# A change to a kernel

A Trainium2 kernel in Tile. Each change is traced through the code before it is run; then its result is given, and at the end why.

## The inputs

From the reference program:

~~~python
D_MODEL = 1024
BATCH = 1
SEQ = 1024
DEPTH = 1
N_MIXERS = 2
EPS = 1e-6
ATT_Q_HEADS = 16
ATT_KV_HEADS = 4
ATT_GROUP = ATT_Q_HEADS // ATT_KV_HEADS
ATT_HEAD_DIM = 64
WINDOW = 128
ATT_BLOCK = 128
REL_BUCKETS = 32
REL_MAX_DIST = 128
RET_HEADS = 4
RET_QK_DIM = D_MODEL // RET_HEADS
RET_V_DIM = 2 * RET_QK_DIM
RET_CHUNK = 128
ROPE_BASE = 10000.0
FFN_HIDDEN = -(-8 * D_MODEL // (3 * 256)) * 256
CHUNK = 64
N_MOD = 6
M_HEADS = 4
M_QK_DIM = 128
M_V_DIM = 256
M_QK_WIDTH = M_HEADS * M_QK_DIM
M_V_WIDTH = M_HEADS * M_V_DIM
CONV_WIDTH = 4
A_HEADS = 8
Q_LORA = 384
KV_LORA = 256
QK_NOPE = 128
QK_ROPE = 64
V_HEAD = 128
A_V_WIDTH = A_HEADS * V_HEAD
ROPE_THETA = 10000.0
Q_BLOCK = 128
N_BRANCHES = 2
IN_SIZES = (M_QK_WIDTH, M_QK_WIDTH, M_V_WIDTH, M_V_WIDTH, M_HEADS, M_HEADS,
            Q_LORA, KV_LORA, QK_ROPE, N_BRANCHES * D_MODEL)
D_IN = sum(IN_SIZES)
IN_SPLIT_POINTS = tuple(sum(IN_SIZES[:i + 1]) for i in range(len(IN_SIZES) - 1))
N_GROUPS = 4
def setup_inputs(seed=0):
    out = dict(first_inputs(seed))
    for name, value in second_inputs(seed + 1).items():
        if name != "x":
            out[name + "_2"] = value
    return out
def setup_inputs(seed=0):
    import zlib
    import numpy as np
    out = dict(_drawn_inputs(seed))
    spreads = {}
    factors = {'att_sink': 64.0,
     'mix_norm_pre': 3.931,
     'mix_norm_post': 2.864,
     'ffn_norm_pre': 2.675,
     'ffn_norm_post': 3.423,
     'mod_b_2': 3.458,
     'norm1_g_2': 8.0,
     'conv_b_2': 8.0,
     'igate_b_2': 64.0,
     'fgate_b_2': 7.545,
     'q_norm_g_2': 8.0,
     'kv_norm_g_2': 8.0,
     'w_uq_2': 3.751,
     'norm2_g_2': 5.39,
     'b_group_2': 7.762,
     'b_router_2': 8.0,
     'final_norm_g_2': 7.517}
    for name, (base, spread) in spreads.items():
        noise = np.random.default_rng([zlib.crc32(name.encode()), seed]).standard_normal(out[name].shape)
        drawn = base * np.exp(spread * noise) if base else spread * noise
        out[name] = __import__('jax').numpy.asarray(drawn.astype(out[name].dtype))
    for name, factor in factors.items():
        out[name] = (out[name] * factor).astype(out[name].dtype)
    return out
~~~

## The kernel

This version passes the check below. Parts that the changes do not touch are left out, as marked.

~~~python
import math
from contextlib import ExitStack
import numpy as np
import concourse.bass as bass
import concourse.tile as tile
from concourse import mybir
from concourse._compat import with_exitstack
F32 = mybir.dt.float32
F32R = mybir.dt.float32r
I32 = mybir.dt.int32
AF = mybir.ActivationFunctionType
OP = mybir.AluOpType
PSUM = bass.MemoryType.PSUM
DRAM = bass.MemoryType.DRAM
S = 1024
D = 1024
NT = 8
# ... lines 18 to 22 left out
def row_bcast(src, n, parts=128, offset=0):
    return bass.AP(tensor=src.tensor, offset=src.offset + offset, ap=[[0, parts], [1, n]])
class Kernel:
# ... lines 26 to 29 left out
        self.const = self.ctx.enter_context(self.tc.tile_pool(name="const", bufs=1))
        c = self.const
        self.ident = c.tile([128, 128], F32, name="ident")
        nc.gpsimd.memset(self.ident, 1.0)
        nc.gpsimd.affine_select(self.ident, self.ident, pattern=[[1, 128]], compare_op=OP.is_equal,
                                fill=0.0, base=0, channel_multiplier=-1)
        self.dram = self.ctx.enter_context(self.tc.tile_pool(name="dram", bufs=1, space=DRAM))
    def pools(self):
        tc, ctx = self.tc, self.ctx
        self.big = ctx.enter_context(tc.tile_pool(name="big", bufs=1))
        self.TL = self.region(3, "TL", F32R)
        self.Y = self.region(1, "Y")
        self.small = ctx.enter_context(tc.tile_pool(name="small", bufs=3))
        self.wp = ctx.enter_context(tc.tile_pool(name="wp", bufs=1))
        self.raw_bufs, self.hl_bufs = 3, 3
        self.k2p = ctx.enter_context(tc.tile_pool(name="k2p", bufs=1))
        self.ps = ctx.enter_context(tc.tile_pool(name="ps", bufs=1, space=PSUM))
    def k4(self, shape, name, dt=F32):
        return self.arena.tile(shape, dt, name=name, tag="k4", bufs=self.k4_bufs)
# ... lines 49 to 52 left out
    def k2(self, shape, name, dt=F32):
        return self.k2p.tile(shape, dt, name=name, tag="k2", bufs=4)
    def h2(self, shape, name, dt=F32):
        return self.arena.tile(shape, dt, name=name, tag="h2", bufs=8)
    def vx(self, shape, name, dt=F32):
        return self.arena.tile(shape, dt, name=name, tag="vx", bufs=4)
    def region(self, r, name, dt=F32):
        return self.big.tile([128, 8, S], dt, name=name, tag=f"R{r}")
    def pmm(self, shape=(128, 512)):
        return self.ps.tile(list(shape), F32, name="mm", tag="mm", bufs=3)
    def ptp(self, shape=(128, 512)):
        return self.ps.tile(list(shape), F32, name="pt", tag="tp", bufs=2)
    def pss(self, shape=(128, 512)):
        return self.ps.tile(list(shape), F32, name="pss", tag="s", bufs=3)
    def pany(self, shape=(128, 512)):
        self.flip = not getattr(self, "flip", False)
        return self.pmm(shape) if self.flip else self.pss(shape)
    def sm(self, name, n):
        return self.small.tile([128, 4], F32, name=name)[:, 0:n]
    def rstd(self, ss, n, scale):
        nc = self.nc
        ms = self.sm("ms", n)
        nc.vector.tensor_scalar(ms, ss, scale, EPS, op0=OP.mult, op1=OP.add)
        y = self.sm("rs", n)
        nc.vector.tensor_scalar(y.bitcast(I32), ms.bitcast(I32), -0.5, 1597463007.0, op0=OP.mult, op1=OP.add)
        t = self.sm("rt", n)
        u = self.sm("ru", n)
        def msyy():
            if n == 1:
                nc.vector.scalar_tensor_tensor(t, y, ms, y, op0=OP.mult, op1=OP.mult)
            else:
                nc.vector.tensor_tensor(t, y, ms, op=OP.mult)
                nc.vector.tensor_tensor(t, t, y, op=OP.mult)
        msyy()
        nc.vector.tensor_scalar(u, t, 0.375, -1.25, op0=OP.mult, op1=OP.add)
        nc.vector.tensor_tensor(u, u, t, op=OP.mult)
        nc.vector.scalar_tensor_tensor(y, u, 1.875, y, op0=OP.add, op1=OP.mult)
        msyy()
        nc.vector.tensor_scalar(t, t, -0.5, 1.5, op0=OP.mult, op1=OP.add)
        nc.vector.tensor_tensor(y, y, t, op=OP.mult)
        return y
    def silu_col(self, cvec, name):
        nc = self.nc
        r = self.k2([8, 128], "crow")
        nc.sync.dma_start(r, cvec.rearrange("o (k p) -> (o k) p", p=128))
        ps = self.ptp()
        nc.tensor.transpose(ps[:, 0:8], r, self.ident[0:8, 0:8])
        out = self.const.tile([128, 8], F32, name=name)
        nc.scalar.activation(out, ps[:, 0:8], AF.Silu)
        return out
    def mod_rows(self, w, j, ccol, out, offset):
        nc = self.nc
        ps = self.pss()
# ... lines 106 to 113 left out
        pt = self.ptp((128, 2, 128))
# ... lines 115 to 118 left out
    def sumsq(self, src, junk):
        nc = self.nc
        ss = self.sm("ss", 1)
        nc.scalar.activation(junk, src, AF.Square, accum_out=ss)
        return ss
    def split(self, h, l, src, engine=None):
        self.nc.scalar.activation(h, src, AF.Copy)
        (engine or self.nc.vector).tensor_tensor(l, src, f32(h), op=OP.subtract)
    def half_to_T(self, half, B):
        nc = self.nc
        for k in range(8):
            ps = self.ptp()
            for i in range(4):
                nc.tensor.transpose(ps[:, i * 128:(i + 1) * 128],
                                    self.Y[:, half * 4 + i, k * 128:(k + 1) * 128], self.ident)
            s = slice(half * 512, half * 512 + 512)
            nc.scalar.activation(self.TH[:, k, s], ps, AF.Identity, bias=B[:, k:k + 1])
            nc.vector.scalar_tensor_tensor(self.TL[:, k, s], ps, B[:, k:k + 1], f32(self.TH[:, k, s]),
                                           op0=OP.add, op1=OP.subtract)
    def raw_unit(self, src, shape=(2, 512)):
        nc = self.nc
        raw = self.wp.tile([128, 1024], F32, name="raw", bufs=self.raw_bufs)
        if not isinstance(src, list):
            src = [src]
        n0 = 0
        raw_v = raw if shape is None else raw[:, :shape[0] * shape[1]].rearrange("p (a b) -> p a b", a=shape[0])
        for s in src:
            if len(src) == 1:
                nc.sync.dma_start(raw_v, s)
            else:
                w = s.shape[-1]
                nc.sync.dma_start(raw_v[:, :, n0:n0 + w], s)
                n0 += w
        return raw
    def wunit(self, src, shape=None, k4=False, dst=None, raw=None):
        n = 1024 if shape is None else shape[0] * shape[1]
        raw = (self.raw_unit(src, shape) if raw is None else raw)[:, :n]
        if dst is not None:
            h, l = dst
        elif k4:
            h, l = self.k4([128, 1024], "uh", F32R), self.k4([128, 1024], "ul", F32R)
        else:
            h = self.wp.tile([128, 1024], F32R, name="wh", bufs=self.hl_bufs)
            l = self.wp.tile([128, 1024], F32R, name="wl", bufs=self.hl_bufs)
        h, l = h[:, :n], l[:, :n]
        self.split(h, l, raw)
        if shape is not None:
            h = h.rearrange("p (a b) -> p a b", a=shape[0])
            l = l.rearrange("p (a b) -> p a b", a=shape[0])
        return h, l
    def mm3(self, ps, triples):
        nc = self.nc
        n = len(triples)
        for i, (ah, al, bh, bl) in enumerate(triples):
            nc.tensor.matmul(ps, ah, bh, start=i == 0, stop=False)
            nc.tensor.matmul(ps, ah, bl, start=False, stop=False)
            nc.tensor.matmul(ps, al, bh, start=False, stop=i == n - 1)
# ... lines 176 to 184 left out
    def all_mods(self, *groups):
        for g in groups:
            yield from self.mod_steps(*g)
    def mod_steps(self, m, cc, vectors, late=0, wl=False):
# ... lines 189 to 193 left out
                raw = self.wp.tile([128, 1024], F32, name="raw", bufs=self.raw_bufs)
# ... lines 195 to 220 left out
        ps = self.ptp()
# ... lines 222 to 225 left out
    def block1_attention(self):
        nc, tc, a = self.nc, self.tc, self.a
        TL, Y = self.TL, self.Y
        ada_w, ada_b = a["ada_w"], a["ada_b"]
        x = a["x"]
        with ExitStack() as ctx:
            at = self.const
            wq = a["att_w_qkv"]
            def wcols(c0, n):
                return wq[0, :, c0:c0 + n].rearrange("(k p) m -> p k m", p=128)
# ... lines 236 to 313 left out
            def project(g, kvu, order, QW=None):
                KH, KL = self.k4([128, S], "KH", F32R), self.k4([128, S], "KL", F32R)
                V = self.arena.tile([128, NT, 64], F32, name="V", tag="v", bufs=2)
                Q = [[None] * 4 for _ in range(2)]
                G[g] = (KH, KL, V, Q)
                for u, half in order:
# ... lines 320 to 324 left out
                    if u is None:
# ... lines 326 to 331 left out
                        if QW is None:
                            QW = q_units(g)
# ... lines 334 to 400 left out
            G = {}
            self.r, self.suffix = {}, {"ada": "", "mod": "_2"}
            mods = self.mod_steps("ada", self.cc, (("G1", 2, (0.0, "mix_norm_post")), ("A2", 4, (1.0, "ffn_norm_pre")),
                                                   ("B2", 3, None)))
# ... lines 405 to 440 left out
    def wo_unit(self, nh, k, dst=None, raw=None):
        return self.wunit(self.wo_src(nh, k), (2, 512), dst=dst, raw=raw)
    def out_proj(self, i, nh, units):
        TH, TL = self.TH, self.TL
        s = slice(i * 128, i * 128 + 128)
        ps = self.pmm()
# ... lines 447 to 449 left out
    def out_proj_first(self):
        units = [self.wo_unit(0, k) for k in range(0, 6, 2)]
        units.append(self.wo_unit(0, 6, [self.k4([128, D], n, F32R) for n in ("uh", "ul")]))
# ... lines 453 to 459 left out
    def residual_norm(self, i, G, A, xin, xout, xt):
# ... lines 461 to 463 left out
        G, A = view(G), view(A)
# ... lines 465 to 474 left out
        nc.vector.scalar_tensor_tensor(Yi, xt, r, A, op0=OP.mult, op1=OP.mult)
        yield
    def xt_slot(self, i, last=False):
        if last:
            raw, t4 = i % 5 > 2, self.k4 if i % 5 == 2 else self.vx
        else:
            raw, t4 = i % 2, self.k4
        t = self.wp.tile([128, D], F32, name="xt", tag="raw", bufs=self.raw_bufs) if raw else t4([128, D], "xt")
        return t.rearrange("p (a b) -> p a b", a=2)
    def norms(self, make):
        live = []
        for i in range(NT):
            live.append(make(i))
            for t in live[:-4:-1]:
                next(t, None)
            yield
        for t in live[:-3:-1]:
            next(t)
        yield
        next(live[-1])
        yield
    def bcast(self, row, name):
# ... lines 497 to 503 stand in the diff
        T3h, T3l = two(self.vx, "t3h"), two(self.vx, "t3l")
        T2h, T2l, T4h, T4l = [two(self.k4, n) for n in ("t2h", "t2l", "t4h", "t4l")]
        a, b = slice(0, 512), slice(512, 1024)
        cut = lambda t: [t[k // 2][:, k % 2] for k in range(4)]
        self.T = T = {"00": ([TH[:, k, a] for k in range(4)], [TL[:, k, a] for k in range(4)]),
                      "10": ([TH[:, 4 + k, a] for k in range(4)], [TL[:, 4 + k, a] for k in range(4)]),
                      "11": ([TH[:, 4 + k, b] for k in range(4)], [TL[:, 4 + k, b] for k in range(4)]),
                      "t1": ([TH[:, k, b] for k in range(4)], [TL[:, k, b] for k in range(4)]),
# ... lines 512 to 516 left out
        def low(n, k, t):
            self.split(T[n][0][k], T[n][1][k], t)
        for k in range(4):
            B0, B1 = B[:, k:k + 1], B[:, 4 + k:5 + k]
            t1, t3 = self.k2([128, 512], "t1"), self.k2([128, 512], "t3")
            t2, t4 = self.h2([128, 512], "t2"), self.h2([128, 512], "t4")
# ... lines 523 to 528 stand in the diff
            nc.scalar.activation(h, p11, AF.Identity, bias=B1)
            V.scalar_tensor_tensor(t2, p11, B1, t1, op0=OP.add, op1=OP.subtract)
            low("t1", k, t1)
            V.tensor_tensor(t3, t2, x00, op=OP.subtract)
            low("t3", k, t3)
            V.scalar_tensor_tensor(t4, p10, B1, t2, op0=OP.add, op1=OP.subtract)
            low("t2", k, t2)
# ... lines 536 to 538 left out
    def left_sums(self, raw, w, s):
        V = self.nc.vector
        a0, a1 = raw[0][:, 0:512], raw[0][:, 512:1024]
        b0, b1 = raw[1][:, 0:512], raw[1][:, 512:1024]
        self.split(w[0], w[1], b1)
        V.tensor_tensor(b1, b0, b1, op=OP.add)
        yield
        V.tensor_tensor(b0, a0, b0, op=OP.subtract)
        V.tensor_tensor(a0, b1, a0, op=OP.subtract)
        yield
        self.split(s[2], s[3], raw[1])
        yield
        V.tensor_tensor(a1, a1, a0, op=OP.subtract)
        self.split(s[0], s[1], raw[0])
        yield
    def left_parts(self, w):
        cut = lambda h, l, n: ([h[:, n * 512 + k * 128:n * 512 + k * 128 + 128] for k in range(4)],
                               [l[:, n * 512 + k * 128:n * 512 + k * 128 + 128] for k in range(4)])
        parts = {"a11": cut(w[0], w[1], 0), "a12": cut(w[0], w[1], 1)}
        if len(w) > 2:
            parts.update(a22=cut(w[2], w[3], 0), s2=cut(w[4], w[5], 0), s4=cut(w[4], w[5], 1),
                         s3=cut(w[6], w[7], 0), s1=cut(w[6], w[7], 1))
        return parts
    def product(self, ps, a, b):
        nc = self.nc
        for k in range(4):
            (ah, al), (bh, bl) = (a[0][k], a[1][k]), (b[0][k], b[1][k])
# ... lines 566 to 571 stand in the diff
        TH, TL, Y = self.TH, self.TL, self.Y
        w_in, w_out = a["ffn_w_in"], a["ffn_w_out"]
        NH = 22
        G1, A2 = self.bcast(self.r["G1"], "G1"), self.bcast(self.r["A2"], "A2")
        B2 = self.load_cols(self.const, self.r["B2"], "B2")
        x1 = self.dram.tile([S, D], F32, name="x1")
        units = [self.wo_unit(1, 0, [self.k4([128, D], n, F32R) for n in ("uh", "ul")], self.wo_raw[0]),
# ... lines 579 to 581 left out
        rows = lambda i: slice(i * 128, i * 128 + 128)
        norms = self.norms(lambda i: self.residual_norm(i, G1, A2, a["x"][0, rows(i), :], x1[rows(i), :],
                                                        self.xt_slot(i)))
        for i in range(NT):
            self.out_proj(i, 1, units)
            next(norms)
            if i == 6:
# ... lines 589 to 715 stand in the diff
        def unit(j, dst):
            U[j] = dst
            self.split(*dst, self.raw_unit(w_out[0, j * 128:(j + 1) * 128, :], None))
        for j in range(5, 8):
            unit(j, wpt())
        OH, OL = self.region(2, "OH", F32R), self.region(3, "OL", F32R)
        for j in range(5):
            unit(j, (OH[:, j], OL[:, j]))
        Y = self.Y = self.region(1, "Y")
# ... lines 725 to 735 left out
        for at, (c, i) in enumerate(todo):
# ... lines 737 to 740 left out
            if (c, i) == (1, 7):
                G2, A3 = self.bcast(self.r["G2"], "G2"), self.bcast(self.r["A3"], "A3")
                B3 = self.load_cols(self.const, self.r["B3"], "B3")
# ... lines 744 to 771 left out
            if c < 2:
                for _ in range(2):
                    next(mods, None)
            else:
                if i == 0:
                    TH, TL = self.TH, self.TL = self.region(2, "TH", F32R), self.region(3, "TL", F32R)
                    norms = self.norms(lambda i: self.residual_norm(
                        i, G2, A3, x1[rows(i), :], self.x2[rows(i), :], self.xt_slot(i, True)))
# ... lines 780 to 795 stand in the diff
        out = []
        nk = self.a[w].shape[1] // 128
        for u, k in enumerate(range(0, nk, per)):
            m = min(per, nk - k)
            src = self.a[w][0, k * 128:(k + m) * 128, c0:c0 + n].rearrange("(k p) m -> p k m", p=128)
            h, l = self.wunit(src, (m, n), k4=u >= k4_from,
                              dst=None if dst is None else (dst[:, 2 * u], dst[:, 2 * u + 1]))
            out += [(h[:, j], l[:, j]) for j in range(m)]
        return out
    def token_rows(self, ps, i, units):
        s = slice(i * 128, i * 128 + 128)
        self.mm3(ps, [(self.TH[:, k, s], self.TL[:, k, s], units[k][0], units[k][1]) for k in range(8)])
    def col_rows(self, ps, half, u):
        s = slice(half * 512, half * 512 + 512)
        self.mm3(ps, [(u[0][:, k], u[1][:, k], self.TH[:, k, s], self.TL[:, k, s]) for k in range(8)])
# ... lines 811 to 826 stand in the diff
            nc.vector.scalar_tensor_tensor(o[:, d:], x[:, :S - d], cw[:, j * 8 + m:j * 8 + m + 1], o[:, d:],
# ... lines 828 to 901 stand in the diff
        shp = [128, heads, 64]
        hs = [128, heads, 32]
        nc.vector.tensor_tensor(tv[:, :, 0:32], xv[:, :, 32:64], cs[:, 1, i, None, 0:32].to_broadcast(hs), op=OP.mult)
# ... lines 905 to 907 left out
    def gate_rows(self):
        nc, tc = self.nc, self.tc
        LI, T1 = self.LI, self.FG
        T2, T3, T4 = self.vx([4, S], "T2"), self.vx([4, S], "T3"), self.vx([4, S], "T4")
        V = nc.vector
        V.scalar_tensor_tensor(T2, T1, -1.0, T1, op0=OP.mult, op1=OP.max)
        nc.scalar.activation(T2, T2, AF.Exp, scale=-1.0)
        V.tensor_scalar(T3, T2, 1.0, None, op0=OP.add)
        nc.scalar.activation(T4, T3, AF.Ln)
        V.scalar_tensor_tensor(T2, T3, -1.0, T2, op0=OP.add, op1=OP.subtract)
        nc.scalar.activation(T3, T4, AF.Exp, scale=-1.0)
        V.tensor_tensor(T2, T2, T3, op=OP.mult)
        V.tensor_tensor(T4, T4, T2, op=OP.subtract)
        V.scalar_tensor_tensor(T1, T1, 0.0, T4, op0=OP.min, op1=OP.subtract)
        nc.gpsimd.memset(T3, 1.0)
        nc.gpsimd.memset(T3[:, 0:S:128], 0.0)
        V.tensor_tensor_scan(T2, T3, T1, 0.0, op0=OP.mult, op1=OP.add)
        V.tensor_tensor(LI, LI, T2, op=OP.subtract)
        nc.gpsimd.memset(T3, 0.0)
        V.tensor_copy(T3[:, 128:S:128], T2[:, 127:S - 128:128])
        V.tensor_tensor_scan(T4, T3, LI, 0.0, op0=OP.add, op1=OP.max)
# ... lines 929 to 931 left out
        V.tensor_tensor(T1, T2, T4, op=OP.add)
        nc.scalar.activation(T1, T1, AF.Exp, scale=-1.0)
# ... lines 934 to 940 left out
        ps = self.ptp((128, 8, 2, 4))
# ... lines 942 to 947 left out
    def mlstm(self):
        nc, tc = self.nc, self.tc
        V = nc.vector
        qs = 128.0 ** -0.5
        R = self.region(1, "ML")
# ... lines 953 to 956 left out
        C = self.vx([128, 4, 258], "C")
        vh, vl, Ch, Cl = [self.k4([128, 4, 258], n, F32R) for n in ("vh", "vl", "Ch", "Cl")]
        SDp, qwp, kwp = [self.k4([128, 2, 4, 128], n, F32R) for n in ("SDp", "qwp", "kwp")]
        for c in range(8):
# ... lines 961 to 969 stand in the diff
            nc.gpsimd.memset(v[:, :, 256:257], 1.0)
            nc.gpsimd.memset(v[:, :, 257:258], 0.0)
            nc.sync.dma_start(v[:, :, 0:256], self.vd[s, :].rearrange("p (h d) -> p h d", h=4))
            self.split(vh, vl, v)
            Dm = self.h2([128, 4, 128], "Dm")
            nc.gpsimd.tensor_tensor(Dm, bc[:, 0:4], causal[:, None, :].to_broadcast([128, 4, 128]), op=OP.add)
# ... lines 976 to 995 left out
            for h in range(4):
                pn = self.pany((128, 258))
                terms = [(SDp[:, 0, h], SDp[:, 1, h], vh[:, h], vl[:, h])]
                if c > 0:
                    terms.append((qwp[:, 0, h], qwp[:, 1, h], Ch[:, h], Cl[:, h]))
                self.mm3(pn, terms)
                rd = self.small.tile([128, 1], F32, name="rd")
# ... lines 1003 to 1010 stand in the diff
                for h in range(4):
                    pC = self.pany((128, 258))
                    self.mm3(pC, [(kwp[:, 0, h], kwp[:, 1, h], vh[:, h], vl[:, h])])
                    if c == 0:
                        V.tensor_copy(C[:, h], pC)
                    else:
                        V.scalar_tensor_tensor(C[:, h], C[:, h], bc[:, 4 + h, 127:128], pC, op0=OP.mult, op1=OP.add)
                self.split(Ch, Cl, C)
            yield
    def block2_mixer(self, dbg=None):
# ... lines 1021 to 1036 stand in the diff
        self.tmd = self.dram.tile([8, 128, S], F32, name="tmd")
        for half in range(2):
            ys = []
            for i in range(4 * half, 4 * half + 4):
                y = self.k4([128, D], "yt")
                nc.sync.dma_start(y, self.ymd[i * 128:(i + 1) * 128, :])
                ys.append(y)
            s = slice(half * 512, half * 512 + 512)
            for k in range(8):
# ... lines 1046 to 1052 stand in the diff
            for half in range(2):
                next(latents, None)
                s = slice(half * 512, half * 512 + 512)
                g = self.h2([128, 512], "g")
                nc.sync.dma_start(g, self.gd[m, :, s])
                nc.scalar.activation(g, g, AF.Sigmoid)
                ps = self.pany()
# ... lines 1060 to 1062 left out
    def latents(self):
# ... lines 1064 to 1069 left out
        for half in range(2):
# ... lines 1071 to 1096 left out
        units = []
# ... lines 1098 to 1102 left out
        for half in range(2):
# ... lines 1104 to 1128 left out
        V = nc.vector
        scale = 192.0 ** -0.5
# ... lines 1131 to 1133 left out
        pair = {}
# ... lines 1135 to 1232 left out
        for _ in project(0):
# ... lines 1234 to 1249 left out
    def merge(self, dbg=None):
# ... lines 1251 to 1254 left out
        MH = self.MH = self.region(2, "MH", F32R)
        Gm, A4 = self.k4([128, D], "Gm"), self.k4([128, D], "A4r")
        u3 = [self.k4([128, 1024], n, F32R) for n in ("uh", "ul")]
        ML = self.ML = [f([128, S], "mgl", F32R) for f in [self.vx] * 4 + [self.k4] * 4]
# ... lines 1259 to 1278 left out
        B4 = [self.k2([128, 512], "B4r") for _ in range(2)]
        for name, dst in (("A4", [A4[:, 0:512], A4[:, 512:1024]]), ("B4", B4)):
# ... lines 1281 to 1286 left out
        self.A4, self.B4 = [self.load_cols(self.const, self.r[n], n) for n in ("A4", "B4")]
        wr = self.router_setup()
        units = []
        for nh in range(2):
# ... lines 1291 to 1326 left out
        nc, a, const = self.nc, self.a, self.const
# ... lines 1328 to 1336 left out
        ps = self.pss((128, 36))
        for k in range(8):
            nc.tensor.matmul(ps, self.B4[:, k:k + 1].to_broadcast([128, 128]), wr[:, k], start=k == 0, stop=k == 7)
        nc.vector.tensor_tensor(self.rbias, self.rbias, ps, op=OP.add)
# ... lines 1341 to 1361 left out
    def route(self, i, wr, A4, B4):
        nc, V = self.nc, self.nc.vector
# ... lines 1364 to 1384 left out
        V.scalar_tensor_tensor(L, lg, r, self.rbias, op0=OP.mult, op1=OP.add)
        G, E = L[:, 0:4], L[:, 4:36].rearrange("p (g x) -> p g x", g=4)
        gm, gi, gs, ge, gx = tmp(1), tmp(1), tmp(1), tmp(4), tmp(4)
        V.tensor_reduce(gm, G, axis=X, op=OP.max)
        V.tensor_scalar(gx, G, gm, None, op0=OP.subtract)
        nc.scalar.activation(ge, gx, AF.Exp, accum_out=gs)
        V.tensor_tensor(h, h, A4, op=OP.mult)
# ... lines 1392 to 1396 left out
        V.tensor_reduce(gi, gx, axis=X, op=OP.max)
# ... lines 1398 to 1412 left out
        V.tensor_tensor(m[1], m[1], m[0], op=OP.subtract)
        nc.scalar.activation(m[1], m[1], AF.Exp)
        V.scalar_tensor_tensor(d, m[1], 1.0, gs, op0=OP.add, op1=OP.mult)
# ... lines 1416 to 1656 left out
    def finish(self, FG, Ge, out):
        nc, V = self.nc, self.nc.vector
        R, O = self.region(2, "yl"), self.region(3, "out")
# ... lines 1660 to 1755 left out
~~~

## The check

Each version is built for the chip and then run in the instruction-level simulator with its race detector on. The run must end, and the outputs must be finite and agree with the reference within bounds. A version can fail by a data race, a semaphore race, a deadlock, NaN or inf, wrong values, a read of memory that it has not written, or a refusal by the build. The simulator fills memory that was never written with NaN and refuses most reads of bytes that still belong to an earlier tile. Tile gives a tile its slot at its first write; tiles of one tag take their slots in the order in which the code first writes them, while other ready work may be reordered; a deadlock over slots is found when the kernel is built. The race detector takes semaphore waits and drains, with what follows from them, as order. Queue order serves between TensorE's matmuls and transposes, except in the row-tile case below; on another engine it does not order a compute instruction's write after an earlier compute instruction's read, whatever the distance. It also counts as data races, when nothing orders them, two engines on one PSUM bank and 32-partition quadrant, reads included; two matmuls from different row tiles of one tiling mode into one bank and quadrant; and two Pool instructions in which different Q7 cores both read or both write the same 16 partitions, the cores being counted from each operand's start partition. A wait on an engine's compute instruction covers its earlier compute instructions. Most reads of SBUF or PSUM bytes last written under another tensor's name are refused, padding included.

## Change 1, to the kernel above

~~~diff
--- before.py
+++ after.py
@@ -497,7 +497,7 @@
         t = self.vx([128, D], name)
         self.nc.sync.dma_start(t, row_bcast(row, D))
         return t
-    def block_sums(self, B):
+    def block_sums(self, B, kept=None):
         nc, V = self.nc, self.nc.vector
         TH, TL, Y = self.TH, self.TL, self.Y
         two = lambda f, n: [f([128, 2, 512], n, F32R) for _ in range(2)]
@@ -523,6 +523,10 @@
             p00, p01 = transposed(self.ptp(), 0, k), transposed(self.ptp(), 1, k)
             x00 = self.k2([128, 512], "x00")
             nc.scalar.activation(x00, p00, AF.Identity, bias=B0)
+            if kept is not None:
+                x01 = self.k2([128, 512], "x01")
+                nc.scalar.activation(x01, p01, AF.Identity, bias=B0)
+                nc.sync.dma_start(kept[k], x01)
             V.scalar_tensor_tensor(t1, p01, B0, x00, op0=OP.add, op1=OP.subtract)
             p11, p10 = transposed(self.pany(), 1, 4 + k), transposed(self.pany(), 0, 4 + k)
             h, l = T["11"][0][k], T["11"][1][k]
@@ -566,6 +570,109 @@
             nc.tensor.matmul(ps, ah, bh, start=k == 0, stop=False)
             nc.tensor.matmul(ps, ah, bl, start=False, stop=False)
             nc.tensor.matmul(ps, al, bh, start=False, stop=k == 3)
+    def seven(self, n, src, B, norms, done, after, beside, kept=None):
+        nc, V = self.nc, self.nc.vector
+        TH, TL = self.TH, self.TL
+        W, TT = {}, {}
+        def upper(j, raw):
+            W[j] = [self.wp.tile([128, 1024], F32R, name=n, bufs=self.hl_bufs) for n in ("wh", "wl")]
+            self.split(W[j][0], W[j][1], raw)
+        def prep(j, lone):
+            raw = [self.raw_unit(u, (8, 128)) for u in src(j)]
+            if not lone:
+                upper(j, raw[0])
+            yield
+            W[j] += [self.k2([128, 512], n, F32R) for n in ("a22h", "a22l")] + [SP[:, j % 2 * 4 + n] for n in range(4)]
+            yield from self.left_sums(raw, W[j][2:4], W[j][4:])
+        def first_two(j):
+            A, T = self.left_parts(W[j]), self.T
+            TT[j] = t = {}
+            ps = self.pany()
+            self.product(ps, A["a11"], T["00"])
+            t[0] = self.h2([128, 512], "p1")
+            nc.scalar.activation(t[0], ps, AF.Copy)
+            yield
+            ps = self.pany()
+            self.product(ps, A["a12"], T["10"])
+            t[2] = self.h2([128, 512], "c11")
+            V.tensor_tensor(t[2], ps, t[0], op=OP.add)
+            done(j, 0, 0, t[2], None)
+        def pair(j, early):
+            A, T = self.left_parts(W[j]), self.T
+            for _ in () if early else first_two(j):
+                yield
+            t = TT[j]
+            def add(dst, src, *ab):
+                ps = self.pany()
+                self.product(ps, A[ab[0]], T[ab[1]])
+                V.tensor_tensor(dst, ps, src, op=OP.add)
+                return ps
+            yield
+            add(t[0], t[0], "s2", "t2")
+            yield
+            t[1], t[3] = self.h2([128, 512], "u4"), self.h2([128, 512], "c22")
+            ps = add(t[1], t[0], "s1", "t1")
+            yield
+            add(t[0], t[0], "s3", "t3")
+            V.tensor_tensor(t[3], ps, t[0], op=OP.add)
+            yield
+            add(t[0], t[0], "a22", "t4")
+            done(j, 1, 0, t[0], t[2])
+            yield
+            add(t[1], t[1], "s4", "11")
+            done(j, 0, 1, t[1], None)
+            done(j, 1, 1, t[3], t[1])
+            del W[j], TT[j]
+        C = []
+        for u in src(0):
+            C += [self.wp.tile([128, 1024], F32R, name=n, bufs=self.hl_bufs) for n in ("wh", "wl")]
+            self.split(C[-2], C[-1], self.raw_unit(u, (8, 128)))
+        upper(1, self.raw_unit(src(1)[0], (8, 128)))
+        self.T = {"00": ([TH[:, k, 0:512] for k in range(4)], [TL[:, k, 0:512] for k in range(4)]),
+                  "10": ([TH[:, 4 + k, 0:512] for k in range(4)], [TL[:, 4 + k, 0:512] for k in range(4)])}
+        parts = [self.left_parts(C[0:2]), self.left_parts(C[2:4])]
+        p1 = []
+        def usual_first():
+            t = [None, None]
+            for n, A in enumerate(parts):
+                ps = self.pany()
+                self.product(ps, A["a11"], self.T["00"])
+                p1.append(self.h2([128, 512], "p1"))
+                nc.scalar.activation(p1[n], ps, AF.Copy)
+                yield
+                ps = self.pany()
+                self.product(ps, A["a12"], self.T["10"])
+                t[n] = self.h2([128, 512], "c1")
+                V.tensor_tensor(t[n], ps, p1[n], op=OP.add)
+                done(0, n, 0, t[n], t[0])
+                yield
+        def usual_second():
+            for n, (A, p) in enumerate(zip(parts, p1)):
+                ps = self.pany()
+                self.mm3(ps, [(A[x][0][k], A[x][1][k], self.T[y][0][k], self.T[y][1][k])
+                              for x, y in (("a11", "t1"), ("a12", "11")) for k in range(4)])
+                V.tensor_tensor(p, ps, p, op=OP.add)
+                done(0, n, 1, p, p1[0])
+        f = usual_first()
+        for _ in norms:
+            next(f, None)
+        for _ in f:
+            pass
+        f = first_two(1)
+        for _ in self.block_sums(B, kept):
+            next(f, None)
+        usual_second()
+        SP = self.region(1, "SP", F32R)
+        for _ in prep(1, True):
+            pass
+        after()
+        for j in range(1, n):
+            nxt = prep(j + 1, False) if j + 1 < n else iter(())
+            for m, _ in enumerate(pair(j, j == 1)):
+                next(nxt, None)
+                beside(j, m)
+            for _ in nxt:
+                pass
     def block1_ffn(self, dbg=None):
         nc, tc, a = self.nc, self.tc, self.a
         V = nc.vector
@@ -589,127 +696,29 @@
                 self.half_to_T(0, B2)
         midd = [self.dram.tile([NH, 128, S], F32, name=n) for n in ("midh", "midl")]
         src = lambda j: [w_in[0, :, c:c + 128].rearrange("(k p) m -> p k m", p=128) for c in (j * 128, (NH + j) * 128)]
-        W, TT = {}, {}
-        def upper(j, raw):
-            W[j] = [self.wp.tile([128, 1024], F32R, name=n, bufs=self.hl_bufs) for n in ("wh", "wl")]
-            self.split(W[j][0], W[j][1], raw)
-        def prep(j, lone):
-            raw = [self.raw_unit(u, (8, 128)) for u in src(j)]
-            if not lone:
-                upper(j, raw[0])
-            yield
-            W[j] += [self.k2([128, 512], n, F32R) for n in ("a22h", "a22l")] + [SP[:, j % 2 * 4 + n] for n in range(4)]
-            yield from self.left_sums(raw, W[j][2:4], W[j][4:])
-        def first_two(j):
-            A, T = self.left_parts(W[j]), self.T
-            TT[j] = t = {}
-            ps = self.pany()
-            self.product(ps, A["a11"], T["00"])
-            t[0] = self.h2([128, 512], "p1")
-            nc.scalar.activation(t[0], ps, AF.Copy)
-            yield
-            ps = self.pany()
-            self.product(ps, A["a12"], T["10"])
-            t[2] = self.h2([128, 512], "sa")
-            V.tensor_tensor(t[2], ps, t[0], op=OP.add)
-            nc.scalar.activation(t[2], t[2], AF.Silu)
-        def out(j, half, m):
+        def done(j, c, half, t, first):
+            if c == 0:
+                nc.scalar.activation(t, t, AF.Silu)
+                return
+            V.tensor_tensor(t, t, first, op=OP.mult)
             s = slice(half * 512, half * 512 + 512)
             h, l = self.h2([128, 512], "mh", F32R), self.h2([128, 512], "ml", F32R)
-            self.split(h, l, m)
+            self.split(h, l, t)
             for d, t in zip(midd, (h, l)):
                 nc.sync.dma_start(d[j, :, s], f32(t))
-        def pair(j, early):
-            A, T = self.left_parts(W[j]), self.T
-            for _ in () if early else first_two(j):
-                yield
-            t = TT[j]
-            def add(dst, src, *ab):
-                ps = self.pany()
-                self.product(ps, A[ab[0]], T[ab[1]])
-                V.tensor_tensor(dst, ps, src, op=OP.add)
-                return ps
-            yield
-            add(t[0], t[0], "s2", "t2")
-            yield
-            t[1], t[3] = self.h2([128, 512], "u4"), self.h2([128, 512], "c22")
-            ps = add(t[1], t[0], "s1", "t1")
-            yield
-            add(t[0], t[0], "s3", "t3")
-            V.tensor_tensor(t[3], ps, t[0], op=OP.add)
-            yield
-            add(t[0], t[0], "a22", "t4")
-            V.tensor_tensor(t[0], t[0], t[2], op=OP.mult)
-            out(j, 0, t[0])
-            yield
-            add(t[1], t[1], "s4", "11")
-            nc.scalar.activation(t[1], t[1], AF.Silu)
-            V.tensor_tensor(t[3], t[3], t[1], op=OP.mult)
-            out(j, 1, t[3])
-            del W[j], TT[j]
-        C = []
-        for u in src(0):
-            C += [self.wp.tile([128, 1024], F32R, name=n, bufs=self.hl_bufs) for n in ("wh", "wl")]
-            self.split(C[-2], C[-1], self.raw_unit(u, (8, 128)))
-        upper(1, self.raw_unit(src(1)[0], (8, 128)))
-        self.T = {"00": ([TH[:, k, 0:512] for k in range(4)], [TL[:, k, 0:512] for k in range(4)]),
-                  "10": ([TH[:, 4 + k, 0:512] for k in range(4)], [TL[:, 4 + k, 0:512] for k in range(4)])}
-        parts = [self.left_parts(C[0:2]), self.left_parts(C[2:4])]
-        kept = []
-        def usual_first():
-            for n, A in enumerate(parts):
-                ps = self.pany()
-                self.product(ps, A["a11"], self.T["00"])
-                p = self.h2([128, 512], "p1")
-                nc.scalar.activation(p, ps, AF.Copy)
-                yield
-                ps = self.pany()
-                self.product(ps, A["a12"], self.T["10"])
-                t = self.h2([128, 512], "c1")
-                V.tensor_tensor(t, ps, p, op=OP.add)
-                kept.extend((p, t))
-                if n == 0:
-                    nc.scalar.activation(t, t, AF.Silu)
-                    yield
-            V.tensor_tensor(t, t, kept[1], op=OP.mult)
-            out(0, 0, t)
-        def usual_second():
-            for A, p in zip(parts, (kept[0], kept[2])):
-                ps = self.pany()
-                self.mm3(ps, [(A[x][0][k], A[x][1][k], self.T[y][0][k], self.T[y][1][k])
-                              for x, y in (("a11", "t1"), ("a12", "11")) for k in range(4)])
-                V.tensor_tensor(p, ps, p, op=OP.add)
-                if p is kept[0]:
-                    nc.scalar.activation(p, p, AF.Silu)
-            V.tensor_tensor(p, p, kept[0], op=OP.mult)
-            out(0, 1, p)
-        f = usual_first()
-        for _ in norms:
-            next(f, None)
-        for _ in f:
+        late = {}
+        def after():
+            cc2 = late["cc2"] = self.silu_col(a["c_2"], "cc2")
+            late["mods"] = self.all_mods(("ada", self.cc, (("G2", 5, (0.0, "ffn_norm_post")),), 3, True),
+                                         ("mod", cc2, (("A3", 1, (1.0, "norm1_g_2")), ("B3", 0, None), ("Gm", 2, None),
+                                                       ("A4", 4, (1.0, "norm2_g_2"))), 3, True))
+        def beside(j, n):
+            if j > 1 and n in (0, 2, 4):
+                next(late["mods"], None)
+        self.seven(NH, src, B2, norms, done, after, beside)
+        for _ in late["mods"]:
             pass
-        f = first_two(1)
-        for k, _ in enumerate(self.block_sums(B2)):
-            next(f, None)
-        usual_second()
-        SP = self.region(1, "SP", F32R)
-        for _ in prep(1, True):
-            pass
-        cc2 = self.silu_col(a["c_2"], "cc2")
-        mods = self.all_mods(("ada", self.cc, (("G2", 5, (0.0, "ffn_norm_post")),), 3, True),
-                             ("mod", cc2, (("A3", 1, (1.0, "norm1_g_2")), ("B3", 0, None), ("Gm", 2, None),
-                                           ("A4", 4, (1.0, "norm2_g_2"))), 3, True))
-        for j in range(1, NH):
-            nxt = prep(j + 1, False) if j + 1 < NH else iter(())
-            for n, _ in enumerate(pair(j, j == 1)):
-                next(nxt, None)
-                if j > 1 and n in (0, 2, 4):
-                    next(mods, None)
-            for _ in nxt:
-                pass
-        for _ in mods:
-            pass
-        mods = self.all_mods(("mod", cc2, (("B4", 3, None), ("Ge", 5, None)), 3))
+        mods = self.all_mods(("mod", late["cc2"], (("B4", 3, None), ("Ge", 5, None)), 3))
         wide = lambda f: [f([128, 1024], n, F32R) for n in ("oh", "ol")]
         wpt = lambda: [self.wp.tile([128, 1024], F32R, name=n, bufs=self.hl_bufs) for n in ("wh", "wl")]
         U = {}
@@ -780,16 +789,7 @@
                 next(norms)
                 if i == 6:
                     self.half_to_T(0, B3)
-        for _ in norms:
-            pass
-        self.qkd = self.dram.tile([8, 128, S], F32, name="qkd")
-        self.convs = [self.conv(m) for m in range(8)]
-        first = self.convs[0:3] + [self.gates()]
-        for u in first:
-            next(u)
-        self.half_to_T(1, B3)
-        for u in first:
-            next(u, None)
+        self.norms2, self.B3 = norms, B3
     def wcols(self, w, c0, n):
         return self.a[w][0, :, c0:c0 + n].rearrange("(k p) m -> p k m", p=128)
     def kunits(self, w, c0, n, per, k4_from=99, dst=None):
@@ -811,16 +811,8 @@
     def conv(self, m):
         nc = self.nc
         cw, cbias = self.cw, self.cbias
-        u = self.wunit(self.wcols("w_in_2", m * 128, 128), (8, 128))
-        x = (self.k4 if m == 2 else self.vx)([128, S], "cx")
-        for half in range(2):
-            s = slice(half * 512, half * 512 + 512)
-            ps = self.pany()
-            self.col_rows(ps, half, u)
-            nc.scalar.activation(x[:, s], ps, AF.Copy)
-            if half == 0:
-                yield
-        o = self.k4([128, S], "co")
+        x, o = self.k4([128, S], "cx"), self.k4([128, S], "co")
+        nc.sync.dma_start(x, self.qkr[m])
         nc.vector.tensor_scalar(o, x, cw[:, 24 + m:25 + m], cbias[:, m:m + 1], op0=OP.mult, op1=OP.add)
         for j in range(3):
             d = 3 - j
@@ -828,74 +820,75 @@
                                            op0=OP.mult, op1=OP.add)
         nc.scalar.activation(o, o, AF.Silu)
         nc.sync.dma_start(self.qkd[m], o)
-    def gates(self):
-        nc, a = self.nc, self.a
-        raw = self.h2([128, 8, 36], "gw")
-        nc.gpsimd.memset(raw, 0.0)
-        nc.sync.dma_start(raw[:, :, 0:4], self.wcols("w_in_2", 3072, 4))
-        nc.sync.dma_start(raw[:, :, 32:36], self.wcols("w_in_2", 3076, 4))
-        gh, gl = self.h2([128, 8, 36], "gwh", F32R), self.h2([128, 8, 36], "gwl", F32R)
-        self.split(gh, gl, raw)
-        gb = self.const.tile([36, 1], F32, name="gbias")
-        nc.sync.dma_start(gb[0:4, :], a["igate_b_2"].rearrange("o h -> h o"))
-        nc.sync.dma_start(gb[32:36, :], a["fgate_b_2"].rearrange("o h -> h o"))
-        self.LI, self.FG = self.k4([4, S], "LI"), self.k4([4, S], "FG")
-        for half in range(2):
-            s = slice(half * 512, half * 512 + 512)
-            ps = self.pany()
-            self.col_rows(ps[0:36], half, (gh, gl))
-            nc.scalar.activation(self.LI[:, s], ps[0:4], AF.Identity, bias=gb[0:4])
-            nc.scalar.activation(self.FG[:, s], ps[32:36], AF.Identity, bias=gb[32:36])
-            yield
     def block2_proj(self):
         nc, tc, a = self.nc, self.tc, self.a
         dram, const = self.dram, self.const
         W = "w_in_2"
         self.cqd = dram.tile([S, 704], F32, name="cqd")
         self.vd = dram.tile([S, D], F32, name="vd")
-        self.od = dram.tile([S, D], F32, name="od")
         self.gd = dram.tile([16, 128, S], F32, name="gd")
         self.ymd = dram.tile([S, D], F32, name="ymd")
-        for m in range(3, 8):
-            for _ in self.convs[m]:
-                pass
-        PU = self.region(1, "PU", F32R)
+        self.qkr, self.qkd, self.og = [dram.tile([8, 128, S], F32, name=n) for n in ("qkr", "qkd", "og")]
+        x01d = dram.tile([4, 128, 512], F32, name="x01d")
+        tiles = [(m * 128, self.qkr[m]) for m in range(8)] + [(2048 + m * 128, self.og[m]) for m in range(8)]
+        tiles += [(3784 + m * 128, self.gd[m]) for m in range(8, 16)]
+        def done(j, c, half, t, first):
+            nc.sync.dma_start(tiles[2 * j + c][1][:, half * 512:half * 512 + 512], t)
+        self.seven(12, lambda j: [self.wcols(W, c0, 128) for c0, _ in tiles[2 * j:2 * j + 2]], self.B3, self.norms2, done,
+                   lambda: None, lambda j, n: None, x01d)
+        for k in range(4):
+            t = self.h2([128, 512], "x01")
+            nc.sync.dma_start(t, x01d[k])
+            self.split(self.TH[:, k, 512:1024], self.TL[:, k, 512:1024], t)
         cs = self.k4([128, 2, NT, 64], "cs")
         nc.sync.dma_start(cs[:, 0], a["rope_cos"].rearrange("(i p) c -> p i c", p=128))
         nc.sync.dma_start(cs[:, 1], a["rope_sin"].rearrange("(i p) c -> p i c", p=128))
-        units = self.kunits(W, 3080, 384, 2, dst=PU)
+        gb = const.tile([36, 1], F32, name="gbias")
+        nc.sync.dma_start(gb[0:4, :], a["igate_b_2"].rearrange("o h -> h o"))
+        nc.sync.dma_start(gb[32:36, :], a["fgate_b_2"].rearrange("o h -> h o"))
+        self.LI, self.FG = self.k4([4, S], "LI"), self.k4([4, S], "FG")
+        PU = self.region(1, "PU", F32R)
+        units = []
+        for u in range(4):
+            raw = self.wp.tile([128, 1024], F32, name="raw", bufs=self.raw_bufs)[:, 0:712].rearrange("p (k c) -> p k c", k=2)
+            nc.gpsimd.memset(raw[:, :, 324:352], 0.0)
+            for c0, n, at in ((3464, 320, 0), (3072, 4, 320), (3076, 4, 352)):
+                nc.sync.dma_start(raw[:, :, at:at + n],
+                                  a[W][0, u * 256:u * 256 + 256, c0:c0 + n].rearrange("(k p) m -> p k m", p=128))
+            h, l = [PU[:, 2 * u + n, 0:712].rearrange("p (k c) -> p k c", k=2) for n in range(2)]
+            self.split(h, l, raw)
+            units += [(h[:, j], l[:, j]) for j in range(2)]
         for i in range(NT):
-            ps = self.pany((128, 384))
-            self.token_rows(ps, i, units)
-            cq = self.h2([128, 384], "cq")
-            r = self.rstd(self.sumsq(ps, cq), 1, 1.0 / 384)
-            nc.scalar.activation(cq, ps, AF.Copy, scale=r)
-            nc.sync.dma_start(self.cqd[i * 128:(i + 1) * 128, 0:384], cq)
-        units = self.kunits(W, 3464, 320, 3)
-        for i in range(NT):
-            ps = self.pany((128, 320))
+            ps = self.pany((128, 356))
             self.token_rows(ps, i, units)
             ck = self.h2([128, 320], "ck")
             r = self.rstd(self.sumsq(ps[:, 0:256], ck[:, 0:256]), 1, 1.0 / 256)
             nc.scalar.activation(ck[:, 0:256], ps[:, 0:256], AF.Copy, scale=r)
             kr = self.h2([128, 2, 64], "kr")
             nc.scalar.activation(kr[:, 0], ps[:, 256:320], AF.Copy)
+            gt = self.k2([128, 36], "gates")
+            nc.scalar.activation(gt, ps[:, 320:356], AF.Copy)
             self.rope(ck[:, 256:320], kr[:, 0], kr[:, 1], cs, i, 1)
             nc.sync.dma_start(self.cqd[i * 128:(i + 1) * 128, 384:704], ck)
+            pt, s = self.ptp((36, 128)), slice(i * 128, i * 128 + 128)
+            nc.tensor.transpose(pt, gt, self.ident)
+            nc.scalar.activation(self.LI[:, s], pt[0:4], AF.Identity, bias=gb[0:4])
+            nc.scalar.activation(self.FG[:, s], pt[32:36], AF.Identity, bias=gb[32:36])
+        for m in range(8):
+            self.conv(m)
         self.yd = dram.tile([S, D], F32, name="yd")
         z = self.k4([128, D], "zero")
         nc.gpsimd.memset(z, 0.0)
         for i in range(NT):
             nc.sync.dma_start(self.yd[i * 128:(i + 1) * 128, :], z)
-        for c0, dst, f in ((1024, self.vd, AF.Copy), (2048, self.od, AF.Sigmoid)):
-            for nh in range(2):
-                units = self.kunits(W, c0 + nh * 512, 512, 2, 3, PU if nh == 0 else None)
-                for i in range(NT):
-                    ps = self.pany()
-                    self.token_rows(ps, i, units)
-                    t = self.k2([128, 512], "vt")
-                    nc.scalar.activation(t, ps, f)
-                    nc.sync.dma_start(dst[i * 128:(i + 1) * 128, nh * 512:nh * 512 + 512], t)
+        for nh in range(2):
+            units = self.kunits(W, 1024 + nh * 512, 512, 2, 3, PU if nh else None)
+            for i in range(NT):
+                ps = self.pany()
+                self.token_rows(ps, i, units)
+                t = self.k2([128, 512], "vt")
+                nc.scalar.activation(t, ps, AF.Copy)
+                nc.sync.dma_start(self.vd[i * 128:(i + 1) * 128, nh * 512:nh * 512 + 512], t)
     def rope(self, out, x, tmp, cs, i, heads):
         nc = self.nc
         xv, tv, ov = [t.rearrange("p (h c) -> p h c", h=heads) for t in (x, tmp, out)]
@@ -961,9 +954,8 @@
             s = slice(c * 128, c * 128 + 128)
             b = 4 * (c % 2)
             qk = R[:, b].rearrange("p (m t) -> p m t", m=8)
-            og, bc, y = R[:, b + 1], R[:, b + 2].rearrange("p (m t) -> p m t", m=8), R[:, b + 3]
+            bc, y = R[:, b + 2].rearrange("p (m t) -> p m t", m=8), R[:, b + 3]
             nc.sync.dma_start(qk, self.qkd[:, :, s].rearrange("m p t -> p m t"))
-            nc.sync.dma_start(og, self.od[s, :])
             nc.sync.dma_start(bc, bass.AP(tensor=self.rr.tensor, offset=self.rr.offset + c * 128,
                                           ap=[[0, 128], [S, 8], [1, 128]]))
             v = self.vx([128, 4, 258], "v")
@@ -1003,8 +995,7 @@
                 V.tensor_scalar(rd, pn[:, 256:257], self.gc[:, c, 1, h:h + 1], None, op0=OP.max)
                 V.scalar_tensor_tensor(rd, pn[:, 256:257], -1.0, rd, op0=OP.mult, op1=OP.max)
                 V.reciprocal(rd, rd)
-                V.scalar_tensor_tensor(y[:, h * 256:h * 256 + 256], pn[:, 0:256], rd, og[:, h * 256:h * 256 + 256],
-                                       op0=OP.mult, op1=OP.mult)
+                nc.scalar.activation(y[:, h * 256:h * 256 + 256], pn[:, 0:256], AF.Copy, scale=rd)
             nc.sync.dma_start(self.ymd[s, :], y)
             yield
             if c < 7:
@@ -1021,16 +1012,24 @@
         nc, tc, a = self.nc, self.tc, self.a
         self.gate_rows()
         step = self.mlstm()
-        for m in range(16):
+        for m in range(8):
             u = self.wunit(self.wcols("w_in_2", 3784 + m * 128, 128), (8, 128))
             for half in range(2):
-                if (m % 2, half) != (1, 1):
-                    next(step)
+                next(step)
                 ps = self.pany()
                 self.col_rows(ps, half, u)
                 t = self.k2([128, 512], "gt")
                 nc.scalar.activation(t, ps, AF.Copy)
                 nc.sync.dma_start(self.gd[m, :, half * 512:half * 512 + 512], t)
+        units = self.kunits("w_in_2", 3080, 384, 2)
+        for i in range(NT):
+            next(step)
+            ps = self.pany((128, 384))
+            self.token_rows(ps, i, units)
+            cq = self.k2([128, 384], "cq")
+            r = self.rstd(self.sumsq(ps, cq), 1, 1.0 / 384)
+            nc.scalar.activation(cq, ps, AF.Copy, scale=r)
+            nc.sync.dma_start(self.cqd[i * 128:(i + 1) * 128, 0:384], cq)
     def branch_m(self):
         nc, a = self.nc, self.a
         TH, TL = self.TH, self.TL
@@ -1046,7 +1045,11 @@
                 ps = self.ptp()
                 for i in range(4):
                     nc.tensor.transpose(ps[:, i * 128:(i + 1) * 128], ys[i][:, k * 128:(k + 1) * 128], self.ident)
-                self.split(TH[:, k, s], TL[:, k, s], ps)
+                g = self.h2([128, 512], "og")
+                nc.sync.dma_start(g, self.og[k, :, s])
+                nc.scalar.activation(g, g, AF.Sigmoid)
+                nc.vector.tensor_tensor(g, ps, g, op=OP.mult)
+                self.split(TH[:, k, s], TL[:, k, s], g)
         latents = self.latents()
         for m in range(8):
             u = self.wunit(self.wcols("w_branch_m_2", m * 128, 128), (8, 128))
~~~

### Trace

1. Hunks in order.
 - `block_sums(B, kept=None)`: when `kept` is given, a fourth `k2` tile `x01` per trip and a DMA to `kept[k]`.
 - `seven`: the FFN's seven-product code, moved into a method with callbacks `done`, `after`, `beside`. It uses tags `wh`, `wl`, `raw`, `k2`, `h2`, `vx`, `k4` and region 1.
 - `block1_ffn`: now calls `seven`; its tail keeps `self.norms2, self.B3` and drops the conv and gate work.
 - `conv`: a plain function that reads `self.qkr[m]` into two `k4` tiles. `gates` is removed.
 - `block2_proj`: `seven(12, ...)`, the restore of x01, a merged 356-column unit in `PU`, gates by transpose, then convs and v.
 - `mlstm`: no `og`; `y` is an ACT copy scaled by `rd`.
 - `block2_mixer`: 8 column units, then a 384-column q-latent projection from `kunits`.
 - `branch_m`: multiplies by the sigmoid of `og`.

2. `block_sums`: do five `k2` tiles collide? Per trip the first writes are `x00`, `x01`, `t1`, `t3`, which is four tiles on `bufs=4`. `x00` of trip k+1 needs one slot back. `x01` frees after its DMA and `x00` after `t3`, and neither needs anything of trip k+1. Trips 0 to 3 go alike. Both ACT and VectorE read `p01`, one tensor in one bank, and Tile serializes that pair. No cycle here.

3. Does `seven` keep block 1's arithmetic? `done(j, 0, 0, t[2], None)` applies Silu to t[2]. `done(j, 1, 0, t[0], t[2])` multiplies by it and splits. `done(j, 0, 1, t[1], None)` precedes `done(j, 1, 1, t[3], t[1])`. For j=0, `done(0, n, 0, t[n], t[0])` gives Silu at n=0 and the product at n=1, and `usual_second` does the same with `p1[0]`. The results equal the removed lines. `late["cc2"]` is set in `after()`, before `beside` asks for it at j > 1.

4. Does block 2's `seven` hand out the right tiles? `tiles` has 8+8+8 = 24 entries, so j runs 0..11 and `src(11)` takes entries 22 and 23. Column starts follow `IN_SIZES`: v 1024, o 2048, gates 3072 and 3076, q latent 3080, kv 3464, rope key 3720, branches 3784. The pairs therefore fill `qkr[0..7]`, `og[0..7]` and `gd[8..15]`. Each output tile gets half 0 and half 1, and no `t` is rewritten after its DMA.

5. Is `TH`, `TL` whole after `seven`? "t1" lies in `TH[:, k, 512:1024]` for k < 4, so x01 is overwritten there. The loop `self.split(self.TH[:, k, 512:1024], ...)` writes it back from `x01d[k]`, which `block_sums` wrote as `p01 + B0`. The quarters "00", "10" and "11" stay as they are; the low half of "11" is set in left-out lines. The restore waits for the products that read "t1", since Tile tracks those reads.

6. Is the merged unit fully written? `raw[:, :, 324:352]` is memset, and the DMAs fill 0:320, 320:324 and 352:356, so all 356 columns have a writer. 2*356 = 712 elements lie inside the 1024 of a `PU` row. `ps` is [128, 356], 1424 bytes, inside a 2 KiB bank.

7. Gates: `nc.tensor.transpose(pt, gt, self.ident)` turns [128, 36] into [36, 128]. `pt[0:4]` and `pt[32:36]` start at partitions 0 and 32. `gb` is read only at rows 0:4 and 32:36, both loaded by DMA. Each trip i fills 128 columns of `LI` and `FG`, and trip 7 ends at 1024.

8. `PU` reuse: the kv units fill all eight rows. With `PU if nh else None` the v units of nh=0 stay out of it, and nh=1 overwrites it. For nh=0, `kunits(..., 512, 2, 3, None)` makes four units: u = 0, 1, 2 take `wh`/`wl`, and `k4_from=3` sends u = 3 to `k4`. That is three units on `self.hl_bufs` = 3, an exact fit.

9. `block2_mixer`, step count: the old loop called `next(step)` 32 − 8 = 24 times. The new one calls it 8*2 + 8 = 24 times. These agree, so no early StopIteration.

10. `block2_mixer`, units: `units = self.kunits("w_in_2", 3080, 384, 2)`. Here `nk` = 8 and `per` = 2, so u runs 0..3. `k4_from` is its default 99, so `k4=u >= k4_from` is false on every trip, and `dst` is None. `wunit` then takes `h = self.wp.tile(..., name="wh", bufs=self.hl_bufs)` and the same for `wl`. Are four slots there? `self.raw_bufs, self.hl_bufs = 3, 3` in `pools` is the only printed assignment.

 By hand: u=0 takes one `wh` slot, u=1 and u=2 the next two, as the column units' matmuls let them go. u=3 needs a fourth. Its first write is ACT's `self.split(h, l, raw)`, which must wait until one of units 0..2 is released.

 When is unit 0 released? `token_rows(ps, i, units)` reads `units[0]` at every i from 0 to 7, so its release depends on the matmuls of i = 7. At i = 0 the chain is `self.mm3` over k = 0..7, and k = 6 and 7 read u=3, which is not written. TensorE runs matmuls in program order, as the Trainium skill's TensorE page says, so unit 0's read at i = 7 comes after the read of u=3 at i = 0. u=3 waits for unit 0's release, and unit 0's release waits for u=3. Units 1 and 2 are held in the same way. The cycle closes.

11. Does another line break it? The removed code for the same 384 columns passed `dst=PU`, so it needed no `wh` slot. The removed `kunits(W, 3464, 320, 3)` made ceil(8/3) = 3 units. Three columns' worth cannot be packed here, as 3*384 = 1152 exceeds the 1024 of a tile. A later change of `hl_bufs` in left-out lines is not shown, and the three-slot layout of step 8 speaks against one. The finding stands.

12. `mlstm`: `nc.scalar.activation(y[...], pn[:, 0:256], AF.Copy, scale=rd)` has a [128, 1] pointer scale in SBUF, which ACTIVATE accepts. `og` is applied later: `ymd` now holds y without the gate.

13. `branch_m`: `nc.vector.tensor_tensor(g, ps, g, op=OP.mult)` has one PSUM input, within the limit of one. `og[k]` is laid out features by tokens, the layout of the transposed `ps`, so rows and columns match. The write in place to `g` is elementwise.

14. Weighing: steps 2 to 9, 12 and 13 show no fault in the printed lines. Step 10 is a cycle over slots of `wh` and `wl`, certain on any schedule because four units must live together on three slots. It would be met while the kernel is built, before any value could be compared. The forecast is a deadlock; the remaining doubt is an unseen change of `hl_bufs`.

Verdict before the run: it deadlocks (chance of passing: 5 in 100).

### Result

The version deadlocked.

~~~text
DeadlockException: Deadlock detected!
Tile wh_13454 (needed by I-13456, InstActivation from kernel.py::125) is waiting for a slot of tag 'wh' (without tag= or offset=, a tile's tag is its name) of pool 'wp' (bufs=3); all of that tag's slots are held by wh_13436, wh_13442, wh_13448.
Tile raw_14446 (needed by I-14447, InstDMACopy from kernel.py::150) is waiting for a slot of tag 'raw' (without tag= or offset=, a tile's tag is its name) of pool 'wp' (bufs=3); all of that tag's slots are held by raw_13452, raw_14249, raw_14437.
Tile yt_14061 (needed by I-14062, InstDMACopy from kernel.py::1041) is waiting for a slot of tag 'k4' of pool 'arena8' (bufs=8); all of that tag's slots are held by Ch_12384, Cl_12385, SDp_12386, qwp_12387, vh_12382, vl_12383, yt_14057, yt_14059.
Tile mm_13921 (needed by I-13922, InstMatmult from kernel.py::173) is waiting for a slot of tag 'mm' (without tag= or offset=, a tile's tag is its name) of pool 'ps' (bufs=3); all of that tag's slots are held by mm_13507, mm_13651, mm_13808.
Tile pss_13933 (needed by I-13934, InstMatmult from kernel.py::173) is waiting for a slot of tag 's' of pool 'ps' (bufs=3); all of that tag's slots are held by pss_13572, pss_13743, pss_13878.
Tile pt_14087 (needed by I-14088, InstMatmult from kernel.py::1047) is waiting for a slot of tag 'tp' of pool 'ps' (bufs=2); all of that tag's slots are held by pt_14065, pt_14076.
Tile og_14166 (needed by I-14167, InstDMACopy from kernel.py::1049) is waiting for a slot of tag 'h2' of pool 'arena8' (bufs=8); all of that tag's slots are held by og_14070, og_14081, og_14092, og_14103, og_14114, og_14125, og_14136, og_14147.
If the tiles on a line above must be live at the same time, raise bufs= for their tag or give some of them another tag.
  line 1755, in kernel: with tile.TileContext(nc) as tc:
~~~

## Trying a fix

Step 10 found this fault: wh_13454 is the q-latent's u=3, and wh_13436, wh_13442 and wh_13448 are its units 0 to 2, on bufs=3. Three units must hold all 3072 columns of weights; cutting by 128 output columns fills three tiles exactly and needs no k4 slot.

~~~diff
--- before.py
+++ after.py
@@ -1022,9 +1022,10 @@
                 nc.scalar.activation(t, ps, AF.Copy)
                 nc.sync.dma_start(self.gd[m, :, half * 512:half * 512 + 512], t)
-        units = self.kunits("w_in_2", 3080, 384, 2)
+        units = [self.kunits("w_in_2", 3080 + n * 128, 128, 8) for n in range(3)]
         for i in range(NT):
             next(step)
             ps = self.pany((128, 384))
-            self.token_rows(ps, i, units)
+            for n, u in enumerate(units):
+                self.token_rows(ps[:, n * 128:n * 128 + 128], i, u)
             cq = self.k2([128, 384], "cq")
             r = self.rstd(self.sumsq(ps, cq), 1, 1.0 / 384)
~~~

Each unit now carries all eight k for 128 columns, 8*128 = 1024 elements, so three `wh` and three `wl` tiles suffice. The three accumulation groups of one PSUM tile run one after another on disjoint columns; a later start clears written-bits, not finished data. The step count stays 24. The other stuck tiles should follow once `TH` is released. What remains is a hidden fault in values, since nothing of this version was ever computed. Chance of passing: 82 in 100.

The patched version passed the check.

The run confirms that three slots suffice; the patched version was not run on a chip. The patch cures the fault and keeps the change, giving up wide matmuls: 72 of 128 columns per row block instead of 24 of 384. "Three units must hold" is too strong: a fourth under another tag with two slots free, or a fourth `wh` and `wl` slot where SBUF has room, would serve. "Once `TH` is released" does not fit the `mm` and `s` lines, which list PSUM slots.

## Why change 1 failed

A slot returns only after its tile's last access, here a read. Tile may begin later row blocks while the first lacks its fourth unit, but each begun block keeps a PSUM slot of `mm` or `s`, three each. Eight blocks do not fit in six slots, so i = 7 cannot begin and the cycle closes.

On a chip. The build stops while the instructions are being ordered, so no program exists and nothing reaches a chip.

The trace in hindsight. The forecast was right, and by the true cause: step 10 decided it. Its appeal to TensorE program order does not hold at build time, where Tile chooses that order: the message lists `pt_14065`, likely first written by a transpose of the later `branch_m`, as holding a slot. The limit of six PSUM slots closes the cycle, so step 14's "certain on any schedule" needed that count too. Step 11 rules out only three rows of weights in one tile; the patched version cuts by output columns instead.

Step 5 is false in "x01 is overwritten there": by the printed lines that half of `TH` had not held x01; `block_sums` puts t1 there directly, and the later loop writes x01 for the first time. The verdict does not rest on it. Step 3 has a slip as well: `beside` asks for `late["mods"]`, not `late["cc2"]`; `after()` sets both. In step 1, `conv` does not read `self.qkr[m]` into two tiles: only `x` is loaded from it, and `o` takes the result.

Steps 10 and 11 left open an unseen change of `hl_bufs`; the message's `bufs=3` settles that. Step 5 also leaned on left-out lines for the low half of "11".

To carry over. When a projection loses its `dst` buffer and falls back to a rotating tag, count the weight units that every row block reads against that tag's `bufs`. If more units than slots must be live in the first block, the others are read to the last, and the PSUM slots cannot hold every block open at once, the build deadlocks.
